# A change to a kernel

A Trainium2 kernel in raw Bass. Each change is traced through the code before it is run; then its result is given, and at the end why.

## The inputs

From the reference program:

~~~python
D_MODEL = 1024
BATCH = 1
SEQ = 256
DEPTH = 2
CHUNK = 64
Q_BLOCK = 128
HEAD_DIM = 64
EPS = 1e-6
NEG_INF = -1e30
A_HEADS = 8
A_KV_HEADS = 2
A_GROUP = A_HEADS // A_KV_HEADS
A_WINDOW = 128
A_WIN_CHUNKS = A_WINDOW // CHUNK
B_HEADS = 8
IDX_HEADS = 8
IDX_DIM = 32
TOPK_MAX = 256
C_HEADS = 8
C_Q_LORA = 384
C_KV_LORA = 256
C_NOPE = 64
C_ROPE = 32
C_V = 64
ROPE_BASE = 10000.0
NUM_BUCKETS = 32
MAX_DISTANCE = 128
N_BRANCH = 3
BRANCH_W = A_HEADS * HEAD_DIM
XA_HEADS = 4
XA_HEAD_DIM = D_MODEL // XA_HEADS
N_MEM = 256
D_FF = 3584
N_EXPERTS = 8
TOP_K_EXPERTS = 2
IN_SPLITS = (A_HEADS * HEAD_DIM, A_KV_HEADS * HEAD_DIM, A_KV_HEADS * HEAD_DIM,
             B_HEADS * HEAD_DIM, HEAD_DIM, HEAD_DIM,
             IDX_HEADS * IDX_DIM, IDX_DIM, IDX_HEADS,
             C_Q_LORA, C_KV_LORA, C_ROPE,
             N_BRANCH * D_MODEL)
IN_COLS = sum(IN_SPLITS)
kernel_name = "chunk_causal_hybrid_gated_mixers_moe"
~~~

The reference program's inputs, by name, type and shape:

~~~text
x: float32 [1, 256, 1024]
mem: float32 [1, 256, 1024]
rel_bias: float32 [32, 16]
norm_mix: float32 [2, 1024]
w_in: float32 [2, 1024, 5448]
sinks: float32 [2, 8]
mla_q_norm: float32 [2, 384]
mla_kv_norm: float32 [2, 256]
mla_w_uq: float32 [2, 384, 768]
mla_w_ukv: float32 [2, 256, 1024]
w_branch: float32 [2, 3, 512, 1024]
w_out: float32 [2, 1024, 1024]
norm_xa: float32 [2, 1024]
norm_mem: float32 [2, 1024]
xa_wq: float32 [2, 1024, 1024]
xa_wkv: float32 [2, 1024, 2048]
xa_wo: float32 [2, 1024, 1024]
norm_ffn: float32 [2, 1024]
ffn_w_gu: float32 [1, 1024, 7168]
ffn_w_down: float32 [1, 3584, 1024]
moe_w_router: float32 [1, 1024, 8]
moe_b_router: float32 [1, 8]
moe_w_gu: float32 [1, 8, 1024, 7168]
moe_w_down: float32 [1, 8, 3584, 1024]
final_norm: float32 [1024]
~~~

## The kernel

This version passes the check below. Parts that the changes do not touch are left out, as marked.

~~~python
from contextlib import ExitStack, contextmanager
import numpy as np
import concourse.bass as bass
from concourse import mybir
F32 = mybir.dt.float32
F32R = mybir.dt.float32r
I32 = mybir.dt.int32
ALU = mybir.AluOpType
ACT = mybir.ActivationFunctionType
AX = mybir.AxisListType
P = 128
S = 256
NT = S // P
D = 1024
# ... lines 15 to 26 left out
F = 3584
E = 8
# ... lines 29 to 35 left out
RAW = 2048
PIECE_SLOTS = 4
PIECE = 1024
UNITS = F // 512 * 6
# ... lines 40 to 45 stand in the diff
    c[:, C_IOTA:C_IOTA + P] = np.arange(P)[None, :]
    c[:, C_TRI:C_TRI + P] = np.arange(P)[:, None] < np.arange(P)[None, :]
    c[:, C_ONES:C_ONES + P] = 1.0
    inv = np.float32(10000.0) ** (-np.arange(0, C_ROPE, 2, dtype=np.float32) / np.float32(C_ROPE))
    ang = np.arange(S, dtype=np.float32)[:, None] * inv[None, :].astype(np.float32)
    for t in range(NT):
# ... lines 52 to 57 stand in the diff
    nf = np.maximum(n, 1).astype(np.float32)
    scaled = np.log(nf / np.float32(exact)) / np.float32(np.log(128 / exact)) * np.float32(half - exact)
    large = np.minimum(exact + scaled.astype(np.int32), half - 1)
    bucket = np.where(rel > 0, half, 0) + np.where(n < exact, n, large)
    onehot = (np.arange(BUCKETS)[:, None] == bucket[None, :]).astype(np.float32)
    return c, onehot
class Tally:
    def __init__(self, nc, ctx, known):
        self.nc, self.ctx, self.known = nc, ctx, known
        self.total, self.steps, self.per_trip = {}, {}, {}
# ... lines 68 to 73 left out
        self.total[s] = 0
        self.names[s] = name
        return s
    def mark(self, sem, *step, by=1):
        self.total[sem] += by
        self.last = (self.names[sem], self.total[sem], self.loop)
        if step:
            self.steps[step] = self.last
        return by
    def same(self, *step):
        self.steps[step] = self.last
# ... lines 85 to 87 left out
    def at(self, *step):
        if self.known is None:
            return 1
        name, value, loop = self.known[0][step]
        if loop is None or loop != self.loop:
            return value
        return (self.pair if name in self.by_pair else self.i) * self.known[1][(loop, name)] + value
    @contextmanager
    def perhaps(self):
        after = dict(self.total)
        yield
        self.total = after
    def previous(self, *step):
        if self.known is None:
            return 1
        name, value, loop = self.known[0][step]
        per_trip = self.known[1][(loop, name)]
        return self.i * per_trip + (value - per_trip)
    def final(self, *step):
        if self.known is None:
            return 1
        name, value, loop = self.known[0][step]
        return value + (self.known[2][loop] - 1) * self.known[1][(loop, name)]
    @contextmanager
    def trips(self, eng, loop, n):
        before = dict(self.total)
# ... lines 114 to 118 left out
        for sem in self.total:
# ... lines 120 to 124 left out
    def pairs(self, eng, loop, n):
        before = dict(self.total)
# ... lines 127 to 132 left out
        for sem in self.total:
# ... lines 134 to 137 left out
class Columns:
    def __init__(self, name, source, rows, col, width, number, unit0, piece0):
        self.name, self.width, self.number = name, width, number
# ... lines 141 to 144 left out
        self.units, self.pieces = [], []
        for k0 in range(0, kt, per_unit):
            ku = min(per_unit, kt - k0)
# ... lines 148 to 154 left out
    blocks, units, pieces, order = {}, [], [], []
    segments = []
    number = 0
    def product(l, name, source, rows, col, cols, step=512):
# ... lines 159 to 193 left out
BLOCKS = [(c, min(WIDE, F - c)) for c in range(0, F, WIDE)]
def mixer_stream(gu, down):
    out = []
    def columns(name, col, width, first):
        ku = RAW // width
        for k in range(0, KD, ku):
            out.append((name, gu, P * k, ku, first + col, width))
    def down_units(col, width):
        for row in range(col, col + width, 256):
            out.append(("D", down, row, 2, 0, D))
    for j, (col, width) in enumerate(BLOCKS):
# ... lines 205 to 210 left out
def trunk(nc, a, out, consts, onehot, known):
    with ExitStack() as ctx:
        tally = Tally(nc, ctx, known)
        mark, same, now, at, previous, final = tally.mark, tally.same, tally.now, tally.at, tally.previous, tally.final
        blocks, units, pieces, order, segments = plan(a)
        room = [nc.sbuf_base if not callable(nc.sbuf_base) else nc.sbuf_base()]
        room[0] = (room[0] + 31) // 32 * 32
        def place(name, shape, dt=F32, offset=None):
            size = int(np.prod(shape[1:])) * 4
            if offset is None:
                offset = room[0]
                room[0] += (size + 31) // 32 * 32
            return nc.alloc_sbuf_tensor_at(name, shape, dt, offset=offset)
# ... lines 224 to 227 left out
        region = room[0]
# ... lines 229 to 232 left out
        biasA_at = room[0]
        biasA = place("biasA", [P, A_H, S])
        biasB = place("biasB", [P, B_H, S])
        cst = place("cst", [P, N_CONST])
# ... lines 237 to 243 left out
        K1 = 1024
# ... lines 245 to 305 left out
        tab = place("tab", [P, 2, E + 2, 4], offset=region + 27 * K1)
        cur = place("cur", [P, 2, 4], offset=region + 27 * K1 + 512)
        gate_back = place("gate_back", [P, 2], offset=region + 27 * K1 + 576)
        rt = place("rt", [P, 12, NT, E], offset=region + 28 * K1)
        r_raw = place("r_raw", [P, KD, E], offset=region + 29 * K1)
        r_hi = place("r_hi", [P, KD, E], F32R, offset=region + 29 * K1 + 256)
        r_lo = place("r_lo", [P, KD, E], F32R, offset=region + 29 * K1 + 512)
# ... lines 313 to 318 stand in the diff
        raw_loaded = [sem(f"raw{i}_loaded") for i in range(RAW_SLOTS)]
        gain_loaded = [sem(f"gain{i}_loaded") for i in range(2)]
        bank_full = [sem(f"bank{b}_full") for b in range(8)]
        act_freed = [sem(f"bank{b}_freed_by_act") for b in range(8)]
        dve_freed = [sem(f"bank{b}_freed_by_dve") for b in range(8)]
        freed = (act_freed, dve_freed)
        bias_stored = sem("bias_stored")
        bias_loaded = sem("bias_loaded")
        choice_ready = sem("choice_ready")
# ... lines 328 to 333 stand in the diff
        tally.by_pair.update(("gather_full", "gather_high", "gather_low", "xg_moved", "xg_moved_low"))
        half_ready = sem("half_ready")
# ... lines 336 to 350 left out
        piece_used = sem("piece_used")
# ... lines 352 to 364 left out
        vector_step = sem("vector_step")
        y_high = sem("y_high")
        x_loaded = [sem(f"x{q}_loaded") for q in range(2)]
        ident_loaded = sem("ident_loaded")
        first_gain_loaded = sem("first_gain_loaded")
        xg_moved = sem("xg_moved")
# ... lines 371 to 376 stand in the diff
            return ap.rearrange("p (h k) -> p h k", h=n)
        def load_unit(sp, n, src, size, l_base=None, m=None):
            slot = n % RAW_SLOTS
            if n >= RAW_SLOTS:
                if m is None:
                    sp.wait_ge(low_ready, last_piece[n - RAW_SLOTS] + 1)
                else:
                    sp.wait_ge(low_ready, now(low_ready, l_base + 2 * (m - RAW_SLOTS) + 2))
            sp.dma_start(raw[:, slot, 0:size].rearrange("p (k n) -> p k n", k=src.shape[1]), src).then_inc(
                raw_loaded[slot], mark(raw_loaded[slot], "raw", n, by=16))
        last_piece = {}
        for blk in order:
            for p_, (u, *_) in enumerate(blk.pieces):
                last_piece[u] = blk.piece0 + p_
        for u0, p0, trips in segments:
            for m in range(UNITS * trips):
                last_piece[u0 + m] = p0 + 2 * m + 1
        class Splitter:
            def __init__(self, eng, high):
                self.eng, self.high, self.next = eng, high, 0
            def one(self, p, unit, off, size):
                slot, ps = unit % RAW_SLOTS, p % PIECE_SLOTS
                src = raw[:, slot, off:off + size]
                if self.high:
                    if off == 0:
                        self.eng.wait_ge(raw_loaded[slot], at("raw", unit))
                    if p >= PIECE_SLOTS:
                        self.eng.wait_ge(piece_used, now(piece_used, p - PIECE_SLOTS + 1))
                    self.eng.activation(whi[:, ps, 0:size], src, ACT.Copy).then_inc(high_ready, mark(high_ready, "high", p))
# ... lines 406 to 490 left out
        def fill(pe, b, reader):
            if tally.total[b, "act"]:
                pe.wait_ge(act_freed[b], now(act_freed[b], tally.total[b, "act"]))
            if tally.total[b, "dve"]:
                pe.wait_ge(dve_freed[b], now(dve_freed[b], tally.total[b, "dve"]))
            tally.total[b, reader] += 1
        MIXERS = {
# ... lines 498 to 505 left out
        def dense_pe(pe, turn_rest, turn_next):
# ... lines 507 to 538 left out
            def columns(p, b0, i, half=None):
                piece(p, [(hT_hi[:, 2 * i + c, t * P:(t + 1) * P], hT_lo[:, 2 * i + c, t * P:(t + 1) * P], c, b0 + t,
                               i == 0 and c == 0, i == 3 and c == 1) for c in range(2) for t in range(NT)],
                      half)
# ... lines 543 to 584 left out
            def pieces(p, n):
                for q in range(p, p + n):
                    sp_.one(q, U0 + (q - P0) // 2, PIECE * ((q - P0) % 2), PIECE)
# ... lines 588 to 611 left out
            def pieces(p, n):
                for q in range(p, p + n):
                    sp_.one(q, U0 + (q - P0) // 2, PIECE * ((q - P0) % 2), PIECE)
# ... lines 615 to 653 left out
        def gather_pe(pe, g, which):
# ... lines 655 to 657 left out
            for n_ in (0, 2):
                if which == "next":
                    for b in GATHER[n_:n_ + 2]:
                        j = 3 if b in (0, 2) else 2
                        if b < 2:
                            pe.wait_ge(act_freed[b], at(g, "silu", j, b))
                        else:
                            pe.wait_ge(dve_freed[b], at(g, "act", j, b - 2))
                for q in range(2):
                    b = GATHER[n_ + q]
                    for low in range(2):
                        for t in range(NT):
                            if low:
                                pe.wait_ge(norm_ready, at("h_lo", t))
                            for i in range(2):
                                k = 2 * (n_ + q) + i
                                src = h_lo[:, t] if low else h_hi[t]
# ... lines 675 to 694 stand in the diff
            l, u0, p0, trips, rnd = MIXERS[g]
            for b in GATHER:
                if tally.total[b, "act"]:
# ... lines 698 to 705 stand in the diff
                          stop=True).then_inc(bank_full[4 + nb], mark(bank_full[4 + nb], g, "empty", nb))
            gather_pe(pe, g, "first")
            keep_busy(pe, 6, 12)
            with tally.pairs(pe, g, trips) as (expert, second):
                q = [0]
                def piece(acts, parts, ends):
                    p = p0 + q[0]
                    q[0] += 1
                    pe.wait_ge(high_ready, at("high", p))
# ... lines 715 to 720 left out
                    for c, (k, b, first, last) in enumerate(parts):
                        wl = wlo[:, p % PIECE_SLOTS, 512 * c:512 * c + 512]
                        ins = pe.matmul(bank[b][:, :], hi[:, k, 0:P], wl, start=False, stop=last)
                        if ends and last and c == 0:
                            ins.then_inc(bank_full[4], mark(bank_full[4], g, "out0"))
                    ins.then_inc(piece_used, mark(piece_used, "used", p))
                def columns(name, j, first=0, last=None):
                    b0 = 0 if name == "G" else 2
                    width = BLOCKS[j][1]
                    if first == 0:
                        for c in range(width // 512):
                            fill(pe, b0 + c, "act" if name == "G" else "dve")
                    per = PIECE // width
                    for i in list(range(KD // per))[first:last]:
                        if name == "G" and j == 0 and i % 2 == 0:
                            pe.wait_ge(gather_low, tally.pair * 4 + at(g, "gathered", "first", max(i // 2, 1)))
                        if per == 1:
                            parts = [(i, b0 + c, i == 0, i == KD - 1) for c in range(2)]
                        else:
                            parts = [(per * i + c, b0, per * i + c == 0, per * i + c == KD - 1) for c in range(per)]
                        piece((xg_hi, xg_lo), parts, False)
                    same(g, name, j)
                def down(j, first=0, last=None):
# ... lines 744 to 751 stand in the diff
                        k = parts[0][2] + i
                        ends = j == len(BLOCKS) - 1 and i == n - 1
# ... lines 754 to 762 left out
                for j in range(N):
                    columns("G", j)
                    if j:
# ... lines 766 to 779 stand in the diff
                        with pe.If(second > 0):
                            gather_pe(pe, g, "next")
# ... lines 782 to 785 left out
                same(g, "out1")
                with pe.If(second < 1):
                    pe.wait_ge(xg_moved, at(g, "moved", 0))
# ... lines 789 to 798 stand in the diff
                for n_, b in enumerate(GATHER):
                    act.wait_ge(gather_full, at(g, "gather", which, n_))
                    act.activation(xg_hi[:, 2 * n_:2 * n_ + 2], heads(bank[b][:, :], 2),
                                   ACT.Copy).then_inc(gather_high, mark(gather_high, "hi", g, "gather", which, n_))
            def move_second():
# ... lines 804 to 814 stand in the diff
            with tally.pairs(act, g, trips) as (expert, second):
                q = [0]
                def pieces(n):
                    for _ in range(n):
                        sp_.one(p0 + q[0], u0 + q[0] // 2, PIECE * (q[0] % 2), PIECE)
                        q[0] += 1
                def high_hidden(j):
                    for c, (b, col, k) in enumerate(hid_parts(j)):
                        act.wait_ge(bank_full[b], at(g, "hid", j, c))
                        act.activation(hidTw_hi[:, k:k + 4], heads(bank[b][:, :], 4), ACT.Copy).then_inc(
                            high_copied, mark(high_copied, "hi", g, "hid", j, c))
                def silu(j):
                    act.wait_ge(piece_used, at(g, "G", j))
                    for c in range(BLOCKS[j][1] // 512):
# ... lines 829 to 839 stand in the diff
                pieces(2)
                for j in (1, 2):
# ... lines 842 to 851 left out
                with act.If(second > 0):
                    high_gathered("next")
# ... lines 854 to 860 stand in the diff
                if which == "next":
                    dve.tensor_copy(gate_back[:, :], cur[:, 0, 2:4]).then_inc(expert_step, mark(expert_step, g, "gate back", which))
                    dve.wait_ge(expert_step, at(g, "gate back", which))
                dve.tensor_copy(cur[:, :, :], row).then_inc(expert_step, mark(expert_step, g, "cur", which))
            def find_places(which, t, q):
                if which == "next":
                    dve.wait_ge(expert_step, at(g, "cur", which))
                place_of = cur[:, q, t:t + 1] if which == "next" else tab[:, rnd, q, t:t + 1]
                dve.tensor_scalar(pick[:, t, q * P:(q + 1) * P], cst[:, C_IOTA:C_IOTA + P], place_of, None,
                                  ALU.is_equal).then_inc(expert_step, mark(expert_step, g, "pick", which))
            def low_gathered(which):
                for n_, b in enumerate(GATHER):
# ... lines 873 to 891 stand in the diff
                for q in range(2):
                    find_places("first", t, q)
            meanwhile()
            find_row("first", tab[:, rnd, 0:2, :])
            low_gathered("first")
            with tally.pairs(dve, g, trips) as (e, second):
                q = [0]
                def pieces(n):
                    for _ in range(n):
                        sp_.one(p0 + q[0], u0 + q[0] // 2, PIECE * (q[0] % 2), PIECE)
                        q[0] += 1
                def low_hidden(j):
                    for c, (b, col, k) in enumerate(hid_parts(j)):
                        dve.wait_ge(high_copied, at("hi", g, "hid", j, c))
                        dve.tensor_tensor(hidTw_lo[:, k:k + 4], heads(bank[b][:, :], 4), hidTw_hi[:, k:k + 4].bitcast(F32),
                                          ALU.subtract).then_inc(dve_freed[b], mark(dve_freed[b], "lo", g, "hid", j, c))
                def act_times_up(j):
                    dve.wait_ge(piece_used, at(g, "U", j))
                    for c in range(BLOCKS[j][1] // 512):
                        cs = slice(512 * c, 512 * c + 512)
# ... lines 912 to 924 stand in the diff
                find_row("next", tab[:, rnd, bass.ds(e + 1, 2), :])
                for t in range(NT):
# ... lines 927 to 947 left out
                    low_gathered("next")
                with dve.If(second < 1):
# ... lines 950 to 958 stand in the diff
        def route(dve):
            dve.wait_ge(bank_full[7], at("logits_turned"))
            dve.wait_ge(router_loaded, at("r_b"))
            for t in range(NT):
                dve.scalar_tensor_tensor(rt[:, 0, t], bank[7][:, t * E:(t + 1) * E], rstd(1, "ffn", t), r_bias[:, :],
                                         ALU.mult, ALU.add).then_inc(*((dve_freed[7], mark(dve_freed[7], "logits")) if t else
                                                                       (vector_step, mark(vector_step))))
            dve.wait_ge(dve_freed[7], at("logits"))
            def step(ins):
                ins.then_inc(vector_step, mark(vector_step))
                dve.wait_ge(vector_step, tally.total[vector_step])
            for t in range(NT):
                dve.max(rt[:, 8, t], rt[:, 0, t]).then_inc(vector_step, mark(vector_step))
            dve.wait_ge(vector_step, tally.total[vector_step])
            dve.tensor_scalar(rs[:, 4:6].unsqueeze(2), rt[:, 8, :, 0:1], -1.0, None, ALU.mult).then_inc(
                top_ready, mark(top_ready, "top"))
            step(dve.memset(rt[:, 8, :, 2:8], -TAKEN))
            for t in range(NT):
                dve.match_replace(rt[:, 1, t], rt[:, 8, t], rt[:, 0, t], TAKEN).then_inc(vector_step, mark(vector_step))
            dve.wait_ge(vector_step, tally.total[vector_step])
            dve.tensor_scalar(rt[:, 5], rt[:, 1], 0.5 * TAKEN, None, ALU.is_lt).then_inc(choice_ready, mark(choice_ready, "chosen"))
            dve.wait_ge(choice_ready, at("chosen"))
# ... lines 981 to 984 left out
            step(dve.reciprocal(rs[:, 8:10], rs[:, 6:8]))
            gates_of = rs[:, 8:10].unsqueeze(2).to_broadcast([P, NT, E])
            for rnd in range(2):
                dve.tensor_tensor(tab[:, rnd, 0:E, 2:4].rearrange("p e t -> p t e"), rt[:, 7], gates_of, ALU.mult).then_inc(
                    vector_step, mark(vector_step))
# ... lines 990 to 997 stand in the diff
                                     ALU.subtract).then_inc(norm_ready, mark(norm_ready, "h_lo", t))
        def route_again(dve):
# ... lines 1000 to 1007 stand in the diff
            sp.dma_start(gain_row[:, :], a["norm_mix"][0:1, :]).then_inc(
                first_gain_loaded, mark(first_gain_loaded, 0, "mix", "gain row", by=16))
            n = 0
            def straight(l):
                nonlocal n
                while units[n] is not None:
                    src, k0, ku, col, width = units[n]
                    view = src.rearrange("(k p) n -> p k n", p=P)[:, k0:k0 + ku, col:col + width]
                    load_unit(sp, n, view, ku * width)
                    n += 1
                    if n == 1:
                        sp.wait_ge(x_loaded[0], at("x_in", 0))
                        sp.dma_start(cst[:, C_IDENT + P:], consts[:, C_IDENT + P:]).then_inc(
                            consts_loaded, mark(consts_loaded, "consts", by=16))
            def dense_gu(j, n, base=None, m0=0, halves=(0, 1, 0, 1), sides=(0, 0, 1, 1)):
                view = a["ffn_w_gu"].rearrange("e (k p) n -> p (e k) n", p=P)
                for m in range(4):
                    src = view[:, 4 * halves[m]:4 * halves[m] + 4, bass.ds(512 * j + F * sides[m], 512)]
                    load_unit(sp, n + m, src, RAW, base, None if base is None else m0 + m)
            def dense_down(k, n, base=None, m0=0):
                view = a["ffn_w_down"].rearrange("e (k p) n -> p (e k) n", p=P)
                for m in range(2):
                    load_unit(sp, n + m, view[:, bass.ds(k + 2 * m, 2), :], RAW, base, None if base is None else m0 + m)
            def expert_trip(g, expert):
# ... lines 1032 to 1037 stand in the diff
            dense_gu(0, U0, halves=(0, 0, 1, 1), sides=(0, 1, 0, 1))
            with tally.trips(sp, "dense", J - 1) as i:
                dense_gu(i + 1, U0 + 4, P0 + 8, 0)
                dense_down(4 * i, U0 + 8, P0 + 8, 4)
            for c in range(2):
                load_unit(sp, U0 + UNITS - 2 + c, a["ffn_w_down"].rearrange("e (k p) n -> p (e k) n", p=P)
# ... lines 1044 to 1048 left out
            def store_out(g):
                for t in range(NT):
                    sp.wait_ge(y_normed, at(g, "fin", "y", t))
                    sp.dma_start(out.rearrange("b (t p) d -> p (b t) d", p=P)[:, t:t + 1, :], y_out[:, t:t + 1, :]).then_inc(
                        out_stored, mark(out_stored, g, "out_stored", t, by=16))
            sp.wait_ge(more_known, at("more"))
# ... lines 1055 to 1065 left out
        def _(pool):
# ... lines 1067 to 1129 left out
            for l in range(DEPTH):
# ... lines 1131 to 1154 left out
                if l:
                    pool.wait_ge(bank_full[7], at(l, "X", "S", 1, 7))
                    pool.dma_start(r_raw[:, :, :], a["moe_w_router"][0].rearrange("(k p) e -> p k e", p=P)).then_inc(
                        router_loaded, mark(router_loaded, "r_w", by=16))
                    pool.dma_start(r_bias[:, :], a["moe_b_router"][0].partition_broadcast(P)).then_inc(
                        router_loaded, mark(router_loaded, "r_b", by=16))
                for t in range(NT):
                    normalise(l, "X", t, X_H, smX[:, t])
# ... lines 1163 to 1178 stand in the diff
        def _(act):
            sp_ = Splitter(act, True)
            def square(key, src, dst, col):
                act.activation(dst, src, ACT.Square, accum_out=stats[:, col:col + 1]).then_inc(
# ... lines 1183 to 1193 left out
            def transposed_high(key, hi, kt0, t, b, kts=4):
                act.wait_ge(bank_full[b], at(*key))
                act.activation(hi[:, kt0:kt0 + kts, t * P:(t + 1) * P], heads(bank[b][:, 0:kts * P], kts), ACT.Copy).then_inc(
# ... lines 1197 to 1270 left out
            for l in range(DEPTH):
# ... lines 1272 to 1439 left out
                if l:
                    def high_of_h(t):
                        act.activation(h_hi[t][:, :], h[:, t, :], ACT.Copy, scale=rstd(l, "ffn", t)).then_inc(
# ... lines 1443 to 1446 left out
                    act.activation(logits_T[:, :], bank[0][0:E, 0:S], ACT.Copy).then_inc(
# ... lines 1448 to 1450 left out
                    for t in range(NT):
                        act.activation(rt[:, 6, t], rt[:, 0, t], ACT.Exp, bias=rs[:, 4 + t:5 + t]).then_inc(
                            exp_ready, mark(exp_ready, "rexp", t))
                    act.activation(stats[:, 94:95], stats[:, 95:96], ACT.Silu).then_inc(exp_ready, mark(exp_ready, "silu's table"))
                    mixer_act(act, sp_, "experts")
                else:
                    dense_act(act, sp_)
                sp_.next = segments[l][1] + PIECES * segments[l][2]
# ... lines 1459 to 1466 stand in the diff
            act.wait_ge(more_known, at("more"))
            again = act.value_load(more[0:1, 0:1], min_val=0, max_val=1)
            final_squares("experts")
# ... lines 1470 to 1846 left out
        def _(dve):
            sp_ = Splitter(dve, False)
            def norm_ms(l, name):
                c0, n = cols(l, name)
                key = (l, name)
# ... lines 1852 to 1863 left out
            def norm(l, name, src, dst, g):
                norm_ms(l, name)
                key = (l, name)
# ... lines 1867 to 1896 left out
            def scaled_scores(l, m, t, heads_of, buf, bias, scale):
                nk = NK[t]
                j0 = S - nk
                for b, hs in heads_of:
                    dve.wait_ge(bank_full[b], at(l, m, "S", t, b))
                    step = hs[1] - hs[0]
# ... lines 1903 to 1907 left out
                    src = heads(bank[b][:, 0:n * nk], n)
                    if bias is None:
                        ins = dve.tensor_scalar(dst, src, scale, None, ALU.mult)
                    else:
                        bv = bias[:, :, j0:S].rearrange("p (g two) k -> p two g k", two=2)[:, hs[0] % 2, hs[0] // 2:hs[0] // 2 + n]
                        ins = dve.scalar_tensor_tensor(dst, src, scale, bv, ALU.mult, ALU.add)
# ... lines 1914 to 1981 left out
            def add_to_x(l, name, b, t):
# ... lines 1983 to 1985 left out
                if name == "WO":
                    ins = dve.scalar_tensor_tensor(x[:, t, cs], bank[bk][:, 0:512], 0.5, x[:, t, cs], ALU.mult, ALU.add)
                else:
                    ins = dve.tensor_tensor(x[:, t, cs], bank[bk][:, 0:512], x[:, t, cs], ALU.add)
                ins.then_inc(dve_freed[bk], mark(dve_freed[bk], "merge", l, name, b, t))
            def index_scores(l, t):
                nk = NK[t]
                sc = score[:, t, 0:nk]
                for n_, hh in enumerate([r + 4 * g for r in range(4) for g in range(2)]):
# ... lines 1995 to 1997 left out
                    src = bank[4 + r][:, g * nk:(g + 1) * nk]
# ... lines 1999 to 2001 left out
                    else:
                        ins = dve.scalar_tensor_tensor(sc, src, w_, sc, ALU.mult, ALU.add)
# ... lines 2004 to 2306 left out
def build(fresh, shapes):
    known = None
    for _ in range(2):
        nc = fresh()
        a = {n: nc.dram_tensor(f"in_{n}", shapes[n], F32, kind="ExternalInput").ap() for n in _INS}
        consts = nc.dram_tensor("in_consts", [P, N_CONST], F32, kind="ExternalInput").ap()
        onehot = nc.dram_tensor("in_onehot", [BUCKETS, 384], F32, kind="ExternalInput").ap()
        out = nc.dram_tensor("out", [1, S, D], F32, kind="ExternalOutput").ap()
        tally = trunk(nc, a, out, consts, onehot, known)
# ... lines 2316 to 2325 left out
~~~

## The check

Each version is built for the chip and then run in the instruction-level simulator with its race detector on. The run must end, and the outputs must be finite and agree with the reference within bounds. A version can fail by a data race, a semaphore race, a deadlock, NaN or inf, wrong values, a read of memory that it has not written, or a refusal by the build. The simulator fills memory that was never written with NaN and refuses most reads of bytes that still belong to an earlier tile.

## Change 1, to the kernel above

~~~diff
--- before.py
+++ after.py
@@ -40,6 +40,8 @@
 PIECES = 2 * UNITS
 C_IDENT, C_IOTA, C_TRI, C_ONES = 0, 128, 256, 384
 C_COS, C_SIN, C_FLIP, N_CONST = 512, 544, 576, 704
+C_ROWS = N_CONST
+N_CONST += E
 def constants():
     c = np.zeros((P, N_CONST), np.float32)
     c[:, C_IDENT:C_IDENT + P] = np.eye(P)
@@ -52,6 +54,7 @@
         c[:, C_COS + 16 * t:C_COS + 16 * t + 16] = np.cos(ang[t * P:(t + 1) * P])
         c[:, C_SIN + 16 * t:C_SIN + 16 * t + 16] = np.sin(ang[t * P:(t + 1) * P])
     c[:, C_FLIP:C_FLIP + P] = np.eye(P)[::-1]
+    c[:, C_ROWS:C_ROWS + E] = P * (np.arange(E)[None, :] + 1)
     rel = np.arange(384) - 255
     half, exact = BUCKETS // 2, BUCKETS // 4
     n = np.abs(rel)
@@ -313,6 +316,12 @@
         r_bias = place("r_bias", [P, E], offset=region + 29 * K1 + 768)
         logits_T = place("logits_T", [E, S], offset=region + 35 * K1)
         rs = place("rs", [P, 16], offset=region + 30 * K1)
+        y_sb = place("y_sb", [P, D], offset=region + 19 * K1)
+        rows = place("rows", [P, NT, 2, D], offset=biasA_at)
+        chosen = place("chosen", [P, 3, NT, 2 * E], offset=region + 30 * K1 + 192)
+        terms = place("terms", [P, 4, NT, E], offset=region + 30 * K1 + 576)
+        row_gate = place("row_gate", [P, 2, NT], offset=region + 30 * K1 + 832)
+        row_at = nc.alloc_sbuf_tensor_at("row_at", [P, 2, NT], mybir.dt.uint32, offset=region + 30 * K1 + 864)
         more = nc.alloc_sbuf_tensor_at("more", [P, 1], I32, offset=region + 30 * K1 + 128)
         assert room[0] <= (nc.sbuf_usable_end if not callable(nc.sbuf_usable_end) else nc.sbuf_usable_end()), room
         sem = tally.semaphore
@@ -328,6 +337,9 @@
         consts_loaded = sem("consts_loaded")
         exp_ready = sem("exp_ready")
         expert_step = sem("expert_step")
+        rows_stored = sem("rows_stored")
+        rows_gathered = sem("rows_gathered")
+        row_step = sem("row_step")
         gather_full = sem("gather_full")
         gather_high = sem("gather_high")
         gather_low = sem("gather_low")
@@ -371,6 +383,7 @@
         xg_moved_low = sem("xg_moved_low")
         y_normed = sem("y_normed")
         bias_dram = nc.dram_tensor("bias_by_difference", [16, 384], F32, kind="Internal")
+        y_rows = nc.dram_tensor("expert_rows", [E * P, D], F32, kind="Internal")
         bank = [ctx.enter_context(nc.psum_tensor(f"bank{b}", [P, 512], F32)) for b in range(8)]
         ident = cst[:, C_IDENT:C_IDENT + P]
         def heads(ap, n):
@@ -675,20 +688,14 @@
                                 ins = pe.matmul(bank[b][:, i * 2 * P:(i + 1) * 2 * P], src[:, k * P:(k + 1) * P], pick[:, t, :],
                                                 start=not low and t == 0 and i == 0, stop=bool(low) and t == NT - 1 and i == 1)
                     ins.then_inc(gather_full, mark(gather_full, g, "gather", which, n_ + q))
-        def back_pe(pe, g, which, t):
-            pe.wait_ge(dve_freed[4], at(g, "y", 0, which))
-            pe.wait_ge(dve_freed[5], at(g, "y", 1, which))
-            for nb in range(2):
-                back_product(pe, g, which, t, nb)
-        def back_product(pe, g, which, t, nb):
-            b = back_bank(which, t, nb)
+        def back_product(pe, g, t, nb):
+            b = back_bank(t, nb)
             fill(pe, b, "dve")
             pe.matmul(bank[b][:, :], scatter[:, t], y_hi[:, 512 * nb:512 * nb + 512], start=True, stop=False)
             pe.matmul(bank[b][:, :], scatter[:, t], y_lo[:, 512 * nb:512 * nb + 512], start=False,
-                      stop=True).then_inc(bank_full[b], mark(bank_full[b], g, "back", which, t, nb))
-        BACK = ((6, 7), (6, 7))
-        def back_bank(which, t, nb):
-            return 2 + nb if which == "last" and t else BACK[t][nb]
+                      stop=True).then_inc(bank_full[b], mark(bank_full[b], g, "back", t, nb))
+        def back_bank(t, nb):
+            return 2 + nb if t else 6 + nb
         def hid_parts(j):
             return [(6 + c, 512 * c, 8 * (j == len(BLOCKS) - 1) + 4 * c) for c in range(BLOCKS[j][1] // 512)]
         def mixer_pe(pe, g):
@@ -698,8 +705,8 @@
                     pe.wait_ge(act_freed[b], now(act_freed[b], tally.total[b, "act"]))
                 if tally.total[b, "dve"]:
                     pe.wait_ge(dve_freed[b], now(dve_freed[b], tally.total[b, "dve"]))
-            fill(pe, 4, "dve")
-            fill(pe, 5, "dve")
+            fill(pe, 4, "act")
+            fill(pe, 5, "act")
             pe.wait_ge(expert_step, at(g, "nothing"))
             for nb in range(2):
                 pe.matmul(bank[4 + nb][:, :], scatter[:, 0], hT_hi[:, 0:2, :], start=True,
@@ -744,8 +751,8 @@
                     parts = hid_parts(j)
                     n = 4 * len(parts)
                     if j == 0 and first == 0:
-                        fill(pe, 4, "dve")
-                        fill(pe, 5, "dve")
+                        fill(pe, 4, "act")
+                        fill(pe, 5, "act")
                     for i in list(range(n))[first:last]:
                         if i % 4 == 0:
                             pe.wait_ge(dve_freed[parts[i // 4][0]], at("lo", g, "hid", j, i // 4))
@@ -766,14 +773,11 @@
                         turn_hidden(j - 1)
                         columns("U", j)
                     else:
-                        back_pe(pe, g, "previous", 0)
                         fill(pe, 5, "act")
                         for t in range(NT):
                             ins = pe.transpose(bank[5][:, t * P:(t + 1) * P], pick[:, t, 0:P].bitcast(F32), ident)
                         ins.then_inc(bank_full[5], mark(bank_full[5], g, "scatter"))
-                        columns("U", j, last=4)
-                        back_pe(pe, g, "previous", 1)
-                        columns("U", j, first=4)
+                        columns("U", j)
                     if j == N - 1:
                         down(j - 1, last=2)
                         turn_hidden(j)
@@ -789,10 +793,13 @@
                     pe.wait_ge(xg_moved_low, at(g, "moved", 1))
                 pe.wait_ge(act_freed[5], at(g, "scatter_out"))
             keep_busy(pe, 0, 9)
+            for nb in range(2):
+                tally.total[4 + nb, "act"] -= 1
+                tally.total[4 + nb, "dve"] += 1
             for t in range(NT):
                 for nb in range(2):
-                    pe.wait_ge(dve_freed[4 + nb], at(g, "y", nb, "last"))
-                    back_product(pe, g, "last", t, nb)
+                    pe.wait_ge(dve_freed[4 + nb], at(g, "y", nb))
+                    back_product(pe, g, t, nb)
         def mixer_act(act, sp_, g):
             l, u0, p0, trips, rnd = MIXERS[g]
             def high_gathered(which):
@@ -804,11 +811,16 @@
                 act.wait_ge(piece_used, at(g, "U", 3))
                 act.activation(xg_hi[:, :, 0:P], xg_hi[:, :, P:2 * P].bitcast(F32), ACT.Copy).then_inc(
                     xg_moved, mark(xg_moved, g, "moved", 0))
-            def take_y(which, full):
+            def take_y(out0, out1):
                 for nb in range(2):
-                    act.wait_ge(full[nb][0], full[nb][1])
+                    act.wait_ge((bank_full[4], piece_used)[nb], (out0, out1)[nb])
+                    act.activation(y_sb[:, 512 * nb:512 * nb + 512], bank[4 + nb][:, :], ACT.Copy).then_inc(
+                        act_freed[4 + nb], mark(act_freed[4 + nb], g, "y out", nb))
+            def last_y(out0, out1):
+                for nb in range(2):
+                    act.wait_ge((bank_full[4], piece_used)[nb], (out0, out1)[nb])
                     act.activation(y_hi[:, 512 * nb:512 * nb + 512], bank[4 + nb][:, :], ACT.Copy).then_inc(
-                        y_high, mark(y_high, g, "y high", nb, which))
+                        y_high, mark(y_high, g, "y high", nb))
             high_gathered("first")
             act.wait_ge(bank_full[4], at(g, "empty", 0))
             act.wait_ge(bank_full[5], at(g, "empty", 1))
@@ -829,11 +841,10 @@
                         act.activation(hidw[:, j % 2, 512 * c:512 * c + 512], bank[c][:, :],
                                        ACT.Silu).then_inc(act_freed[c], mark(act_freed[c], g, "silu", j, c))
                 pieces(3)
-                take_y("previous", [(bank_full[4], previous(g, "out0")), (piece_used, previous(g, "out1"))])
+                take_y(previous(g, "out0"), previous(g, "out1"))
                 pieces(9)
                 silu(0)
                 pieces(2)
-                act.wait_ge(bank_full[BACK[1][1]], at(g, "back", "previous", 1, 1))
                 act.wait_ge(bank_full[5], at(g, "scatter"))
                 act.activation(scatter[:, :, :], heads(bank[5][:, 0:2 * P], 2),
                                ACT.Copy).then_inc(act_freed[5], mark(act_freed[5], g, "scatter_out"))
@@ -854,7 +865,7 @@
                 with act.If(second < 1):
                     move_second()
                 pieces(7)
-            take_y("last", [(bank_full[4], final(g, "out0")), (piece_used, final(g, "out1"))])
+            last_y(final(g, "out0"), final(g, "out1"))
         def mixer_dve(dve, sp_, g, meanwhile=lambda: None):
             l, u0, p0, trips, rnd = MIXERS[g]
             def find_row(which, row):
@@ -873,19 +884,29 @@
                     dve.wait_ge(gather_high, at("hi", g, "gather", which, n_))
                     dve.tensor_tensor(xg_lo[:, 2 * n_:2 * n_ + 2], heads(bank[b][:, :], 2), xg_hi[:, 2 * n_:2 * n_ + 2].bitcast(F32),
                                       ALU.subtract).then_inc(gather_low, mark(gather_low, g, "gathered", which, n_))
-            def take_y(which):
+            def last_y():
                 for nb in range(2):
-                    dve.wait_ge(y_high, at(g, "y high", nb, which))
+                    dve.wait_ge(y_high, at(g, "y high", nb))
                     cs = slice(512 * nb, 512 * nb + 512)
                     dve.tensor_tensor(y_lo[:, cs], bank[4 + nb][:, :], y_hi[:, cs].bitcast(F32), ALU.subtract).then_inc(
-                        dve_freed[4 + nb], mark(dve_freed[4 + nb], g, "y", nb, which))
-            def add_back(which, t):
+                        dve_freed[4 + nb], mark(dve_freed[4 + nb], g, "y", nb))
+            def add_rows():
+                dve.wait_ge(row_step, at(g, "row places"))
+                for i in range(2):
+                    for t in range(NT):
+                        dve.wait_ge(rows_gathered, at(g, "rows", i, t))
+                        if i:
+                            dve.wait_ge(vector_step, at(g, "row added", 0, t))
+                        dve.scalar_tensor_tensor(x[:, t, :], rows[:, t, i, :], row_gate[:, i, t:t + 1], x[:, t, :], ALU.mult,
+                                                 ALU.add).then_inc(vector_step, mark(vector_step, g, "row added", i, t))
+            def add_back(t):
+                dve.wait_ge(vector_step, at(g, "row added", 1, t))
                 for nb in range(2):
-                    b = back_bank(which, t, nb)
-                    dve.wait_ge(bank_full[b], at(g, "back", which, t, nb))
+                    b = back_bank(t, nb)
+                    dve.wait_ge(bank_full[b], at(g, "back", t, nb))
                     cs = slice(512 * nb, 512 * nb + 512)
                     dve.scalar_tensor_tensor(x[:, t, cs], bank[b][:, :], gate_back[:, t:t + 1], x[:, t, cs], ALU.mult,
-                                             ALU.add).then_inc(dve_freed[b], mark(dve_freed[b], g, "added", which, t, nb))
+                                             ALU.add).then_inc(dve_freed[b], mark(dve_freed[b], g, "added", t, nb))
             if g == "experts2":
                 nothing_yet(dve, g)
             for t in range(NT):
@@ -912,13 +933,7 @@
                         dve.wait_ge(act_freed[c], at(g, "silu", j, c))
                         dve.tensor_tensor(hidw[:, j % 2, cs], hidw[:, j % 2, cs], bank[2 + c][:, :], ALU.mult).then_inc(
                             dve_freed[2 + c], mark(dve_freed[2 + c], g, "act", j, c))
-                pieces(3)
-                take_y("previous")
-                pieces(7)
-                add_back("previous", 0)
-                pieces(4)
-                add_back("previous", 1)
-                pieces(6)
+                pieces(20)
                 act_times_up(0)
                 pieces(1)
                 dve.wait_ge(bank_full[5], at(g, "scatter"))
@@ -950,9 +965,10 @@
                     dve.tensor_copy(xg_lo[:, :, 0:P], xg_lo[:, :, P:2 * P].bitcast(F32)).then_inc(
                         xg_moved_low, mark(xg_moved_low, g, "moved", 1))
                 pieces(7)
-            take_y("last")
+            add_rows()
+            last_y()
             for t in range(NT):
-                add_back("last", t)
+                add_back(t)
         def nothing_yet(dve, g):
             dve.memset(gate_back[:, :], 0.0).then_inc(expert_step, mark(expert_step, g, "gate back", "first"))
             dve.memset(scatter[:, :, :].bitcast(F32), 0.0).then_inc(expert_step, mark(expert_step, g, "nothing"))
@@ -990,8 +1006,9 @@
             dve.memset(tab[:, :, E:, :], 4096.0).then_inc(vector_step, mark(vector_step))
             nothing_yet(dve, "experts")
             dve.wait_ge(bank_full[6], at("places"))
-            step(dve.tensor_tensor(tab[:, 0, 0:E, 0:2].rearrange("p e t -> p t e"), bank[6][:, 0:16].rearrange("p (t e) -> p t e", t=NT),
-                                   rt[:, 9], ALU.add))
+            dve.tensor_tensor(tab[:, 0, 0:E, 0:2].rearrange("p e t -> p t e"), bank[6][:, 0:16].rearrange("p (t e) -> p t e", t=NT),
+                              rt[:, 9], ALU.add).then_inc(vector_step, mark(vector_step, "table", 0))
+            dve.wait_ge(vector_step, at("table", 0))
         def split_h(dve, t):
             dve.wait_ge(high_copied, at("h_hi", t))
             dve.scalar_tensor_tensor(h_lo[:, t, :], h[:, t, :], rstd(1, "ffn", t), h_hi[t][:, :].bitcast(F32), ALU.mult,
@@ -1000,8 +1017,8 @@
             dve.tensor_reduce(rs[:, 10:11], bank[6][:, 16:24], AX.X, ALU.max).then_inc(dve_freed[6], mark(dve_freed[6], "ranks"))
             dve.wait_ge(dve_freed[6], at("ranks"))
             dve.tensor_scalar(more[:, :], rs[:, 10:11], P + 0.5, None, ALU.is_gt).then_inc(more_known, mark(more_known, "more"))
-            dve.tensor_scalar(tab[:, 1, 0:E, 0:2], tab[:, 0, 0:E, 0:2], -float(P), None, ALU.add).then_inc(vector_step, mark(vector_step))
-            dve.wait_ge(vector_step, tally.total[vector_step])
+            dve.tensor_scalar(tab[:, 1, 0:E, 0:2], tab[:, 0, 0:E, 0:2], -float(P), None, ALU.add).then_inc(vector_step, mark(vector_step, "table", 1))
+            dve.wait_ge(vector_step, at("table", 1))
         block = ctx.enter_context(nc.Block())
         @block.sync
         def _(sp):
@@ -1032,6 +1049,13 @@
                 l, u0, p0, trips, rnd = MIXERS[g]
                 stream = mixer_stream(a["moe_w_gu"][0], a["moe_w_down"][0])
                 for m, (_, src, row, ku, col, width) in enumerate(stream):
+                    if m == 9:
+                        for nb in range(2):
+                            sp.wait_ge(act_freed[4 + nb], at(g, "y out", nb))
+                        sp.dma_start(y_rows.ap().rearrange("(e p) d -> p e d", p=P)[:, bass.ds(expert, 1), :],
+                                     y_sb[:, :].unsqueeze(1)).then_inc(rows_stored, mark(rows_stored, g, "row block", by=16))
+                    if m == 15:
+                        sp.wait_ge(rows_stored, at(g, "row block"))
                     view = src[bass.ds(expert, 1)].rearrange("e (k p) n -> p (e k) n", p=P)[:, row // P:row // P + ku, col:col + width]
                     load_unit(sp, u0 + m, view, ku * width, p0, m)
             straight(0)
@@ -1163,16 +1187,59 @@
                 power((l, "ffn"), cols(l, "ffn"))
             pool.wait_ge(norm_ready, at(1, "ffn", "h", 1, 1))
             load_gain(0, ("fin", "gain"), a["final_norm"])
+            def find_rows(g):
+                rnd = MIXERS[g][4]
+                def step(ins, *key):
+                    ins.then_inc(row_step, mark(row_step, *key))
+                    pool.wait_ge(row_step, tally.total[row_step])
+                pool.wait_ge(vector_step, at("table", rnd))
+                pool.wait_ge(consts_loaded, at("consts"))
+                place_of = tab[:, rnd, 0:E - 1, 0:2].rearrange("p e t -> p t e")
+                gate_of = tab[:, rnd, 0:E - 1, 2:4].rearrange("p e t -> p t e")
+                some = slice(0, E - 1)
+                inside, count, first = (chosen[:, i, :, E:2 * E - 1] for i in range(3))
+                def before(i, d):
+                    return chosen[:, i, :, E - d:2 * E - 1 - d]
+                step(pool.memset(chosen[:, :, :, :], 0.0))
+                step(pool.memset(terms[:, :, :, :], 0.0))
+                step(pool.tensor_scalar(inside, place_of, -0.5, None, ALU.is_gt))
+                step(pool.tensor_scalar(count, place_of, P - 0.5, None, ALU.is_lt))
+                step(pool.tensor_tensor(inside, inside, count, ALU.mult))
+                step(pool.tensor_tensor(count, inside, before(0, 1), ALU.add))
+                step(pool.tensor_tensor(first, count, before(1, 2), ALU.add))
+                step(pool.tensor_tensor(count, first, before(2, 4), ALU.add))
+                step(pool.tensor_scalar(first, count, -1.0, 2.0, ALU.mult, ALU.add))
+                step(pool.tensor_tensor(first, first, inside, ALU.mult))
+                step(pool.tensor_tensor(count, inside, first, ALU.subtract))
+                step(pool.tensor_tensor(terms[:, 0, :, some], place_of, cst[:, C_ROWS:C_ROWS + E - 1].unsqueeze(1).to_broadcast([P, NT, E - 1]),
+                                        ALU.add))
+                step(pool.tensor_tensor(terms[:, 1, :, some], terms[:, 0, :, some], count, ALU.mult))
+                step(pool.tensor_tensor(terms[:, 0, :, some], terms[:, 0, :, some], first, ALU.mult))
+                step(pool.tensor_tensor(terms[:, 2, :, some], gate_of, first, ALU.mult))
+                step(pool.tensor_tensor(terms[:, 3, :, some], gate_of, count, ALU.mult))
+                for n_ in (4, 2, 1):
+                    step(pool.tensor_tensor(terms[:, :, :, 0:n_], terms[:, :, :, 0:n_], terms[:, :, :, n_:2 * n_], ALU.add))
+                step(pool.tensor_copy(row_at[:, :, :], terms[:, 0:2, :, 0]))
+                step(pool.tensor_copy(row_gate[:, :, :], terms[:, 2:4, :, 0]))
+                same(g, "row places")
+                pool.wait_ge(rows_stored, final(g, "row block"))
+                for i in range(2):
+                    for t in range(NT):
+                        pool.indirect_dma_start(rows[:, t, i, :], None, y_rows.ap(),
+                                                bass.IndirectOffsetOnAxis(ap=row_at[:, i, t:t + 1], axis=0)).then_inc(
+                                                    rows_gathered, mark(rows_gathered, g, "rows", i, t, by=16))
             def final_power(g):
                 c = FIN_COLS[g]
                 for t in range(NT):
                     pool.wait_ge(mean_ready, at(g, "fin", "ms", t))
                     pool.tensor_tensor(stats[:, c + 4 + t:c + 5 + t], stats[:, c + 2 + t:c + 3 + t], stats[:, 95:96],
                                        ALU.pow).then_inc(rstd_ready, mark(rstd_ready, g, "fin", "rstd", t))
+            find_rows("experts")
             pool.wait_ge(more_known, at("more"))
             again = pool.value_load(more[0:1, 0:1], min_val=0, max_val=1)
             final_power("experts")
             with tally.perhaps(), pool.If(again > 0):
+                find_rows("experts2")
                 final_power("experts2")
             pool.drain()
         @block.scalar
@@ -1459,8 +1526,8 @@
             def final_squares(g):
                 for t in range(NT):
                     for nb in range(2):
-                        b = back_bank("last", t, nb)
-                        act.wait_ge(dve_freed[b], at(g, "added", "last", t, nb))
+                        b = back_bank(t, nb)
+                        act.wait_ge(dve_freed[b], at(g, "added", t, nb))
                         cs = slice(512 * nb, 512 * nb + 512)
                         act.activation(y_junk[:, t, cs], x[:, t, cs], ACT.Square, accum_out=half_sq(0, nb, t)).then_inc(
                             squares_ready, mark(squares_ready, g, "fin", "ssq", nb, t))
~~~

### Trace

1. The hunks, in order.
 - Constants: `C_ROWS = 704`, `N_CONST` 712; row c holds `P*(e+1)`.
 - Places: `y_sb` at region+19K, `rows` over `biasA_at`, `chosen`, `terms`, `row_gate`, `row_at` in region+30K.
 - Semaphores `rows_stored`, `rows_gathered`, `row_step`; DRAM `expert_rows` of [1024, 1024].
 - PE: per-trip scatter products removed; banks 4 and 5 now freed by "act" in the loop; a tally swap after it.
 - ACT: `take_y` copies banks 4/5 to `y_sb`; `last_y` writes `y_hi`.
 - DVE: per-trip `take_y` and `add_back` removed; `add_rows` added.
 - Route: the "table" marks.
 - SP: store of `y_sb` at m == 9, wait at m == 15.
 - Pool: `find_rows`, with four indirect gathers.
 - `final_squares`: key names.

2. Space. `y_sb` is 4 KiB, region+19K to 23K. `chosen` is 3*2*16*4 = 384 bytes, 192 to 576. `terms` is 4*2*8*4 = 256, 576 to 832. `row_gate` is 16 bytes at 832, and `row_at` 16 at 864. `rs` ends at 64 and `more` is at 128. These do not overlap one another. `rows` is 2*2*1024*4 = 16 KiB per partition; `biasA` plus `biasB` are 8*256*4*2 = 16 KiB, so it covers exactly both. `cst` grows by 32 bytes. Tiles placed at 19K to 23K or 31K lie in omitted lines.

3. Are the constants sized and loaded? `N_CONST` is rebound before `constants()`, and the second load is `cst[:, C_IDENT + P:]`, reaching 712. `consts` in `build` uses `N_CONST` too. C_ROWS+7 = 711 is inside. The Pool wait on `at("consts")` covers that load.

4. Trip meaning. `y_rows[expert]` is stored at m == 9 of a trip, after `at(g, "y out", nb)` of that trip. In the trip for expert e, `take_y(previous(...))` copies the output of expert e-1, since `out0` and `out1` are taken at `i*per_trip + value - per_trip`. So block e holds expert e-1: block 0 holds the initial "empty" product, block 1 expert 0, block 7 expert 6. `C_ROWS` is P*(e+1), so expert e's row is 128(e+1)+place. This matches, and e runs to 6, as in `0:E - 1`; expert 7 stays on the scatter path with `last_y`. The trips equal E if the omitted `MIXERS` says so.

5. On trip 0, is there something finite in `y_sb`? Bank 4 and 5 were written by the "empty" matmuls from zero `scatter` in the full array and `hT_hi`. `previous` with i = 0 gives the value before the loop. ACT also waits for `bank_full[4]` and `[5]` "empty" ahead of the loop. Block 0 is then finite, and tokens without a second row fall to row 0 with gate 0.

6. Does each token have rows in range? `inside` is place in [0,127], count is the inclusive prefix. Reading: inside at chosen[0], count at [1], first at [2], 7 columns from 8 to 14. `before(0,1)` is columns 7..13, zero at 7. Then first = count + shift 2 of chosen[1]: pairs to fours. Count = first + shift 4 of chosen[2]: eight. `count` was written in columns 8..14 only, so pads stay 0. Is the in-place form sound? `count = first + before(2,4)` has a separate output. Then first = 2 - count, times inside: 1 for the first, 0 for the second. Count = inside - first: 0 for the first, 1 for the second. With top-2, no third occurs. Correct. Unchosen places: `tab` places for unchosen tokens must lie outside [0,127], as the one-hot `pick` demands. For round 1, place-128 is negative for round 0's tokens, so -0.5 excludes them.

7. The tree: `terms[..., 0:4] += [4:8]`, where column 7 is zero by memset. Then 2, 1. Indices are exact fp32 integers below 1024; the copy to uint32 converts. Gates lie in `terms[2:4]`, dims [P,2,NT], matching `row_gate`. The indirect DMA, with offsets [P,1], is issued from gpsimd, as the Trainium skill's page "DMA: Bandwidth & Descriptors" states for indirect DMAs. `pool.tensor_scalar` with two ops is SBUF only; no PSUM operand appears.

8. Could Pool read `tab` while something writes it? For rnd 0 it waits `at("table", 0)`, the last write into `tab[:, 0]` places; gates were written earlier on the same engine and semaphore `vector_step`. That increment order rests on DVE, which is strict FIFO. `at("table", 1)` likewise. Pool reaches `at("table", 0)` ahead of the experts loop, on the same footing as DVE.

9. `vector_step` now grows after the route by "row added". `step` waits `tally.total`; in `route_again` the `at("table",1)` is used instead, with `perhaps` restoring totals. In `add_rows`, the four updates: i=0 t=0, t=1, then i=1 t=0 waits for its value. Order on the semaphore holds. But `mark` in `experts2` under `perhaps` runs again from `route_again` values: monotone within the order on DVE.

10. `row_step` in `find_rows`: `same(g, "row places")` takes `tally.last`, the last `row_step` mark, and DVE waits for it before reading `row_gate`. `row_gate` is rewritten in round 2 by Pool: Pool passes `more_known`, then `final_power("experts")` waiting for `mean_ready`, which follows `final_squares` and so `add_back`, which waits `row added`. Round 1 readers are done. `rows` likewise.

11. Does `find_rows("experts2")` wait for stored blocks? `rows_stored` `final(g, "row block")` is the count after the last trip. SP waits `at(g,"row block")` at m == 15 of each trip, so two stores never overlap, and 16 increments are unambiguous. Were round 1 gathers of `y_rows` done before round 2 stores? Round 2's stores wait for `y out` of experts2, which follows ACT's `final_squares("experts")`, after `add_back` and so after `rows_gathered`. Closed. On `rows_gathered`, four gathers are in flight on one semaphore at 16 each. DVE waits `at(g, "rows", 0, 0)` = 16 while the other three can be adding increments. Can a wait for 16 be met by different increments?

12. The Trainium skill's "DMA: Bandwidth & Descriptors" answers it: two DMAs in flight sharing one semaphore let "wait sem ≥ 16·(k+1)" pass before DMA k has landed, since later engine completions fill the count. In code, `pool.indirect_dma_start(...)` is issued four times with no wait between them, each `.then_inc(rows_gathered, mark(... by=16))`. DVE waits 16, 32, 48, 64. At the wait for 16, the increments of gather (0,1) may already have arrived, and `rows[:, 0, 0, :]` is read. No printed line orders gather (0,0) before gather (0,1). Could DVE arrive only after all? `add_rows` waits `row places` and then 16 at once; nothing makes the value 64 first. Other sharing, `router_loaded` "r_w" and "r_b", also puts two DMAs issued from Pool on one semaphore, with waits printed for the later value "r_b" only; 32 is a full count. `out_stored` waits are omitted. The intermediate wait is therefore new in kind.

13. Is `y_sb` overwritten while stored? The next trip's `take_y` on ACT follows `pieces(3)`, which needs raw units of that trip, loaded by SP after its m == 15 wait on the store. Piece 3 of the next trip needs unit 0 of that trip, and SP issues in order. The ACT wait on `raw_loaded` transitively follows `rows_stored`. Closed. Deadlock at m == 9: units up to 8 are loaded, giving 18 pieces; `take_y` comes after 3 pieces plus earlier work. `load_unit` for m=9 waits after. The output of the previous expert is finished by earlier units. Closed.

14. PE banks 4/5: `fill(pe, 4, "act")` waits `act_freed[4]` total. After the loop the tally moves one from "act" to "dve": the last fill is consumed by `last_y`, with `dve_freed` marked "y". Fill count: before-loop 1, in-loop 1 per trip for bank 4 and 2 for bank 5; ACT frees as many per trip. Consistent.

15. `bias` bytes under `rows`: `biasA` is last read in the layer 1 mixers, and Pool gathers after all experts' blocks. Closed.

16. Forecast: arithmetic, slots and lifetimes close. The intermediate waits on `rows_gathered`, with four gathers in flight from the Pool queue, are open to mixed increments. That breaks first as a semaphore race.

Verdict before the run: it fails with a semaphore race (chance of passing: 30 in 100).

### Result

The version failed with a semaphore race.

~~~text
SemaphoreRace: DVE (I-13988) waits for semaphore $139 rows_gathered >= 16, which can be met by Pool (I-1439) (incremented it to 16) and also by Pool (I-1448) (incremented it to 64): on hardware the wait may pass after either.
~~~

## Trying a fix

Step 12 found this fault: `rows_gathered >= 16` on DVE is its wait for the first of four unordered gathers, and 16 and 64 are their counts (I-1439, I-1448). Only the full count identifies landed rows; one wait for it needs no further semaphores.

~~~diff
--- before.py
+++ after.py
@@ -893,7 +893,7 @@
             def add_rows():
                 dve.wait_ge(row_step, at(g, "row places"))
+                dve.wait_ge(rows_gathered, at(g, "rows", 1, NT - 1))
                 for i in range(2):
                     for t in range(NT):
-                        dve.wait_ge(rows_gathered, at(g, "rows", i, t))
                         if i:
                             dve.wait_ge(vector_step, at(g, "row added", 0, t))
~~~

A wait for 64 needs all four increments, and the second round's gathers come after it through `add_back`, `final_squares` and `mean_ready`, so no uncounted increment can meet it. No space, semaphore or tally changes, and Pool does not need DVE's `add_rows` to finish its first gathers, so no deadlock arises. The remaining risk is a hidden second fault: `y_sb` and the grown region share bytes with tiles placed in left-out lines. Chance of passing: 77 in 100.

The patched version passed the check.

The pass confirms that waiting for all four gathers cures the fault; the patched version was not run on a chip. Adding the first rows can no longer overlap the later gathers; the rest of the change stays. No printed line shows a second place to mend. The forecast's "the grown region" is false: `cst` grows, by 32 bytes, and `y_sb` has a fixed offset from `region`. Its risk from shared bytes guessed at left-out lines.

## Why change 1 failed

The deciding rule is in the Trainium skill's page "DMA: Bandwidth & Descriptors": DMAs in flight that share a semaphore can fill each other's count, and stale reads from it were observed on trn2. Before the change no rows were gathered by DMA here: `add_back` read PSUM behind `bank_full`. On a chip the output could be wrong, since `x` could take in stale `rows`; no chip run of this kernel is shown.

The trace in hindsight. Step 12 decided it, with the right cause. Step 13 has a false detail. Step 13 says "Piece 3 of the next trip needs unit 0"; by `u0 + q[0] // 2`, pieces 0 and 1 use unit 0, while pieces 2 and 3 use unit 1. Its ordering holds, because SP issues that load too after the previous trip's wait at m == 15. Step 9 is loose where it says that "experts2" marks "from `route_again` values": `perhaps` lets the block go on from the totals on entry, which also hold the four "row added" marks of "experts"; the order that it needs still holds. Steps 4, 6 and 15 lean on left-out lines: the trip count in `MIXERS`, the places of unchosen tokens, and the last read of `biasA`. The patched version leaves all three as they were and passed, so none of them made this check fail; the left-out lines themselves stay unseen.

To carry over. When a change issues several DMAs on one semaphore without waits between them, check each wait for less than their full sum: another DMA's increments can meet it. Of the counts on that semaphore, only the full total shows that any one of them has landed.
